# A change to a kernel

A Trainium2 kernel in Tile for eight cores. Each change is traced through the code before it is run; then its result is given, and at the end why.

## The inputs

From the reference program:

~~~python
D_MODEL = 1024
BATCH = 1
SEQ = 4096
DEPTH = 1
CHUNK = 64
Q_BLOCK = 128
FOX_HEADS = 8
FOX_HEAD_DIM = 64
FOX_WIDTH = FOX_HEADS * FOX_HEAD_DIM
RET_HEADS = 4
RET_HEAD_DIM = 128
RET_WIDTH = RET_HEADS * RET_HEAD_DIM
D_MIX = FOX_WIDTH + RET_WIDTH
SPLIT_SIZES = [FOX_WIDTH, FOX_WIDTH, FOX_WIDTH, FOX_WIDTH, FOX_HEADS, RET_WIDTH, RET_WIDTH, RET_WIDTH, RET_WIDTH]
D_IN = sum(SPLIT_SIZES)
ROPE_BASE = 10000.0
NORM_EPS = 1e-6
GN_EPS = 1e-5
kernel_name = "hybrid_fox_retention_block"
_drawn_inputs = setup_float32
def setup_float32(seed: int = 0) -> dict:
    key = jax.random.key(0)
    kx, kg1, kin, kfb, kout, kg2 = jax.random.split(key, 6)
    x = jax.random.normal(kx, (BATCH, SEQ, D_MODEL), jnp.float32)
    pre_norm_gain = 1.0 + 0.02 * jax.random.normal(kg1, (DEPTH, D_MODEL), jnp.float32)
    w_in = jax.random.normal(kin, (DEPTH, D_MODEL, D_IN), jnp.float32) * (D_MODEL ** -0.5)
    fox_forget_bias = jnp.linspace(1.0, 6.0, FOX_HEADS, dtype=jnp.float32)[None, :] + 0.01 * jax.random.normal(kfb, (DEPTH, FOX_HEADS), jnp.float32)
    w_out = jax.random.normal(kout, (DEPTH, D_MIX, D_MODEL), jnp.float32) * (D_MIX ** -0.5)
    post_norm_gain = 1.0 + 0.02 * jax.random.normal(kg2, (DEPTH, D_MODEL), jnp.float32)
    return {"x": x, "pre_norm_gain": pre_norm_gain, "w_in": w_in, "fox_forget_bias": fox_forget_bias, "w_out": w_out, "post_norm_gain": post_norm_gain}
def setup_float32(seed=0):
    import zlib
    import numpy as np
    out = dict(_drawn_inputs(seed))
    spreads = {}
    factors = {}
    for name, (base, spread) in spreads.items():
        noise = np.random.default_rng([zlib.crc32(name.encode()), seed]).standard_normal(out[name].shape)
        drawn = base * np.exp(spread * noise) if base else spread * noise
        out[name] = __import__('jax').numpy.asarray(drawn.astype(out[name].dtype))
    for name, factor in factors.items():
        out[name] = (out[name] * factor).astype(out[name].dtype)
    return out
def setup_inputs():
    return {k: jnp.asarray(v).astype(jnp.bfloat16) for k, v in setup_float32(0).items()}
~~~

## The kernel

This version passes the check below.

~~~python
import numpy as np
import ml_dtypes
import concourse.bass as bass
import concourse.tile as tile
from concourse import mybir
from concourse.libnrt import (
    PhysicalAddress,
    crosses_d2d,
    get_dma_mask_from_physical,
    logical_to_physical_core_id,
)
from concourse.kernels.custom_comms.mesh import (
    tile_mesh_allgather_device,
    tile_mesh_alltoall_device,
)
BF = mybir.dt.bfloat16
F32 = mybir.dt.float32
ACT = mybir.ActivationFunctionType
ALU = mybir.AluOpType
AX = mybir.AxisListType
GROUPS = [list(range(8))]
NP_BF = ml_dtypes.bfloat16
AXES = ("core_a", "core_b", "hbm")
VW = 68
def input_shard_spec():
    return {"x": (None, AXES, None)}
def _tables():
    lg = np.log1p(-np.exp(np.linspace(np.log(1.0 / 32), np.log(1.0 / 512), 4)))
    inv = 1.0 / (10000.0 ** (np.arange(64) / 64.0))
    ang = np.arange(4096)[:, None] * inv[None, :]
    cos, sin = np.cos(ang), np.sin(ang)
    rope = np.stack([cos, -sin, sin], 1).reshape(8, 4, 128, 3, 64).transpose(0, 2, 1, 3, 4)
    rope = np.ascontiguousarray(rope.reshape(8, 128, 768)).astype(NP_BF)
    i = np.arange(128)
    sc = 128.0 ** -0.5
    dec = np.zeros((128, 4, 4, 128))
    for h in range(4):
        for d in range(4):
            m = np.exp(lg[h] * np.abs(128 * d + i[None, :] - i[:, None]))
            if d == 0:
                m = m * ((i[:, None] // 64) <= (i[None, :] // 64))
            dec[:, h, d, :] = m * sc
    dec = dec.reshape(128, 2048).astype(NP_BF)
    loc = np.arange(512)
    qdec = np.exp(lg[:, None] * (loc[None, :] + 1.0))
    qdec = np.broadcast_to(qdec.reshape(1, 2048), (128, 2048)).astype(NP_BF)
    kdec = np.exp(lg[None, None, :] * (511.0 - (np.arange(4)[None, :, None] * 128 + i[:, None, None]))) * sc
    kdec = kdec.reshape(128, 16).astype(np.float32)
    wst = np.zeros((8, 8, 4))
    for r in range(8):
        for s in range(r):
            wst[r, s] = np.exp(lg * 512.0 * (r - 1 - s))
    wst = np.broadcast_to(wst.reshape(8, 1, 32), (8, 128, 32)).astype(np.float32)
    tri = (i[:, None] <= i[None, :]).astype(NP_BF)
    ident = np.eye(128).astype(NP_BF)
    neg = np.where(i[:, None] > i[None, :], -1e30, 0.0).astype(NP_BF)
    ones = np.ones((128, 128)).astype(NP_BF)
    blk = np.zeros((128, 2))
    blk[:64, 0] = 1
    blk[64:, 1] = 1
    cst = np.concatenate([tri, ident, neg, ones, blk.astype(NP_BF)], axis=1)
    return rope, dec, np.ascontiguousarray(qdec), kdec, np.ascontiguousarray(wst), cst
def kernel(tc, ins, outs):
    nc = tc.nc
    out = outs[0]
    rope_np, dec_np, qdec_np, kdec_np, wst_np, cst_np = _tables()
    rope_d = nc.inline_tensor(rope_np, name="ropetab")
    dec_d = nc.inline_tensor(dec_np, name="dectab")
    qdec_d = nc.inline_tensor(qdec_np, name="qdectab")
    kdec_d = nc.inline_tensor(kdec_np, name="kdectab")
    wst_d = nc.inline_tensor(wst_np, name="wsttab")
    cst_d = nc.inline_tensor(cst_np, name="csttab")
    x = ins["x"][0]
    w_in = ins["w_in"][0].rearrange("(k p) c -> p k c", p=128)
    w_out = ins["w_out"][0].rearrange("(k p) c -> p k c", p=128)
    pid = nc.sync.partition_id()
    from contextlib import ExitStack
    with ExitStack() as es:
        cp = es.enter_context(tc.sbuf_pool(name="const", bufs=1))
        wk = es.enter_context(tc.sbuf_pool(name="work", bufs=2))
        pp = es.enter_context(tc.sbuf_pool(name="pt", bufs=3))
        ps_s = es.enter_context(tc.psum_pool(name="ps_s", bufs=2))
        ps_a = es.enter_context(tc.psum_pool(name="ps_a", bufs=1))
        ps_g = es.enter_context(tc.psum_pool(name="ps_g", bufs=2))
        def T(name, shape, dt=BF, tag="", bufs=None):
            return cp.tile(shape, dt, name=name, tag=tag or name, bufs=bufs)
        xin = T("xin", [128, 4, 1024])
        cst = T("cst", [128, 514])
        g1b = T("g1b", [128, 1024])
        nc.scalar.dma_start(out=cst[:, 0:256], in_=cst_d[:, 0:256])
        for t in range(4):
            nc.sync.dma_start(out=xin[:, t, :], in_=x[t * 128:(t + 1) * 128, :])
        nc.scalar.dma_start(out=g1b[:], in_=ins["pre_norm_gain"][0:1, :].broadcast_to([128, 1024]))
        nc.scalar.dma_start(out=cst[:, 256:514], in_=cst_d[:, 256:514])
        tri, ident, neg, ones = cst[:, 0:128], cst[:, 128:256], cst[:, 256:384], cst[:, 384:512]
        def wload(name, c0, n, eng):
            t = T(name, [128, 8, n], tag="w" if n == 512 else "", bufs=4 if n == 512 else None)
            for k in ((0, 4), (4, 8)) if name == "wfv" else ((0, 8),):
                eng.dma_start(out=t[:, k[0]:k[1]], in_=w_in[:, k[0]:k[1], c0:c0 + n])
            return t
        wfv = wload("wfv", 1024, 512, nc.sync)
        wff = wload("wff", 2048, 8, nc.gpsimd)
        fbb = T("fbb", [128, 8])
        nc.gpsimd.dma_start(out=fbb[:], in_=ins["fox_forget_bias"][0:1, :].broadcast_to([128, 8]))
        wfk = wload("wfk", 512, 512, nc.sync)
        wfq = wload("wfq", 0, 512, nc.sync)
        wrk = wload("wrk", 2568, 512, nc.sync)
        rope = T("rope", [128, 4, 3, 64])
        nc.sync.dma_start(out=rope[:], in_=rope_d[bass.ds(pid, 1)].rearrange("o p (t c d) -> p (o t) c d", t=4, c=3))
        kdec = T("kdec", [128, 4, 4], F32)
        nc.sync.dma_start(out=kdec[:], in_=kdec_d[:, :].rearrange("p (t h) -> p t h", t=4))
        wst = T("wst", [128, 8, 4], F32)
        nc.sync.dma_start(out=wst[:], in_=wst_d[bass.ds(pid, 1)].rearrange("o p (r h) -> p (o r) h", r=8))
        wrv = wload("wrv", 3080, 512, nc.sync)
        wrq = wload("wrq", 2056, 512, nc.sync)
        dec = T("dec", [128, 4, 512])
        nc.sync.dma_start(out=dec[:], in_=dec_d[:, :].rearrange("p (h c) -> p h c", h=4))
        qdec = T("qdec", [128, 4, 512])
        nc.sync.dma_start(out=qdec[:], in_=qdec_d[:, :].rearrange("p (h c) -> p h c", h=4))
        wfz = wload("wfz", 1536, 512, nc.sync)
        wrz = wload("wrz", 3592, 512, nc.sync)
        wo = T("wo", [128, 8, 1024])
        nc.sync.dma_start(out=wo[:], in_=w_out)
        g2b = T("g2b", [128, 1024])
        nc.sync.dma_start(out=g2b[:], in_=ins["post_norm_gain"][0:1, :].broadcast_to([128, 1024]))
        mhalf = T("mhalf", [128, 16], F32)
        nc.vector.memset(mhalf[:], -0.5)
        def rsqrt(o, i, n):
            nc.gpsimd.tensor_tensor(out=o, in0=i, in1=mhalf[:, 0:n], op=ALU.pow)
        ENG = mybir.EngineType
        from collections import deque
        from itertools import chain
        es.enter_context(tc.manual_schedule(engines={ENG.PE, ENG.Activation, ENG.DVE, ENG.Pool}))
        xT = T("xT", [128, 8, 512])
        KT = T("KT", [128, 8, 512])
        QT = T("QT", [128, 8, 512])
        nc.gpsimd.memset(QT[64:128].rearrange("p r c -> p (r c)").bitcast(F32), 0.0)
        v_send = T("v_send", [128, 8, 4, VW], tag="vsz")
        one32 = T("one32", [128, 32], F32)
        nc.vector.memset(one32[:], 1.0)
        pf = ps_a.tile([128, 4, 8], F32, name="acc0")
        warm = T("warm", [128, 1], F32)
        nc.scalar.activation(warm[:], one32[:, 0:1], ACT.Square)
        ring = {"wide": True, "n": 0}
        def gtile(shape, dt=F32):
            ring["n"] += 1
            if ring["wide"] and ring["n"] % 2:
                return ps_s.tile(shape, dt, name="st")
            return ps_g.tile(shape, dt, name="g")
        def proj_mm(p, w, t, ks=range(8)):
            for k in ks:
                nc.tensor.matmul(p[:], lhsT=xT[:, k, t * 128:(t + 1) * 128], rhs=w[:, k, :], start=(k == 0), stop=(k == 7))
        def proj_nat(w, t):
            p = gtile([128, 512], F32)
            proj_mm(p, w, t)
            return p
        def norm_stat(t):
            ssq = wk.tile([128, 1], F32, name="ssq", bufs=4)
            if t != 1:
                sq = wk.tile([128, 1024], BF, name="y")
                nc.scalar.activation(sq[:], xin[:, t, :], ACT.Square, accum_out=ssq[:])
            else:
                sqv = wk.tile([128, 1024], BF, name="y")
                nc.vector.scalar_tensor_tensor(out=sqv[:], in0=xin[:, t, :], scalar=1.0, in1=xin[:, t, :], op0=ALU.mult, op1=ALU.mult, accum_out=ssq[:])
            return ssq
        def norm_rstd(ssq):
            ms = wk.tile([128, 1], F32, name="ms", bufs=4)
            nc.vector.tensor_scalar(ms[:], ssq[:], 1.0 / 1024, 1e-6, op0=ALU.mult, op1=ALU.add)
            rstd = wk.tile([128, 1], F32, name="rstd", bufs=4)
            rsqrt(rstd[:], ms[:], 1)
            return rstd
        def norm_scale(t, rstd):
            xs = wk.tile([128, 1024], BF, name="xs")
            nc.vector.scalar_tensor_tensor(out=xs[:], in0=xin[:, t, :], scalar=rstd[:], in1=g1b[:], op0=ALU.mult, op1=ALU.mult)
            return xs
        def norm_tr(t, xs):
            pt = gtile([128, 8, 128], BF)
            for k in range(8):
                nc.tensor.transpose(pt[:, k, :], xs[:, k * 128:(k + 1) * 128], ident)
            nc.scalar.copy(out=xT[:, :, t * 128:(t + 1) * 128], in_=pt[:])
        def v_tile(t):
            for k in range(8):
                nc.tensor.matmul(pf[:, t, :], lhsT=xT[:, k, t * 128:(t + 1) * 128], rhs=wff[:, k, :], start=(k == 0), stop=(k == 7), skip_group_check=True)
            p = proj_nat(wfv, t)
            nc.vector.tensor_copy(out=v_send[:, :, t, 0:64], in_=p[:].rearrange("p (h d) -> p h d", h=8))
        sqs = [norm_stat(t) for t in (0, 1, 2, 3)]
        rstds = [norm_rstd(q) for q in sqs[:2]]
        xs0 = norm_scale(0, rstds[0])
        xs1 = norm_scale(1, rstds[1])
        rstds += [norm_rstd(q) for q in sqs[2:]]
        norm_tr(0, xs0)
        norm_tr(1, xs1)
        xs2 = norm_scale(2, rstds[2])
        v_tile(0)
        norm_tr(2, xs2)
        xs3 = norm_scale(3, rstds[3])
        norm_tr(3, xs3)
        nc.gpsimd.memset(v_send[:, :, :, 64:VW], 2.0)
        nc.gpsimd.memset(KT[64:128].rearrange("p r c -> p (r c)").bitcast(F32), 0.0)
        nc.gpsimd.memset(KT[64:66, :, :], 1.0)
        for t in range(1, 4):
            v_tile(t)
        fl = T("fl", [128, 4, 8], F32)
        nc.vector.tensor_tensor(out=fl[:], in0=pf[:], in1=fbb[:].unsqueeze(1).broadcast_to([128, 4, 8]), op=ALU.add)
        fa = T("fa", [128, 32], F32)
        flf = fl[:].rearrange("p t h -> p (t h)")
        nc.scalar.activation(fa[:], flf, ACT.Abs)
        fe = T("fe", [128, 32], F32)
        nc.scalar.activation(fe[:], fa[:], ACT.Exp, scale=-1.0)
        fln = T("fln", [128, 32], F32)
        nc.scalar.activation(fln[:], fe[:], ACT.Ln, bias=1.0)
        logf = T("logf", [128, 4, 8], F32)
        nc.vector.scalar_tensor_tensor(out=logf[:].rearrange("p t h -> p (t h)"), in0=flf, scalar=0.0, in1=fln[:], op0=ALU.min, op1=ALU.subtract)
        lf_th = logf[:].rearrange("p t h -> p h t")
        nc.vector.tensor_copy(out=v_send[:, :, :, 65], in_=lf_th)
        nc.vector.tensor_tensor(out=v_send[:, :, :, 66], in0=lf_th, in1=v_send[:, :, :, 65], op=ALU.subtract)
        Vr = T("Vr", [128, 32, VW])
        tile_mesh_alltoall_device(tc, Vr[:].rearrange("p (r t) c -> p r (t c)", r=8), v_send[:].rearrange("p r t c -> p r (t c)"), replica_groups=GROUPS)
        for which, w in ((1, wfk), (0, wfq)):
            qk_send = T(f"qk_send{which}", [64, 8, 512], tag="big", bufs=2)
            for m in range(4):
                p = gtile([128, 512], F32)
                for k in range(8):
                    nc.tensor.matmul(p[:], lhsT=w[:, k, m * 128:(m + 1) * 128], rhs=xT[:, k, :], start=(k == 0), stop=(k == 7))
                sc = 1.0 if which else 0.125
                nc.scalar.activation(qk_send[:, 2 * m, :], p[0:64, :], ACT.Copy, scale=sc)
                nc.vector.tensor_scalar(qk_send[:, 2 * m + 1, :], p[64:128, :], sc, None, op0=ALU.mult)
            tile_mesh_alltoall_device(tc, (KT if which else QT)[0:64], qk_send[:], replica_groups=GROUPS)
        qT = T("qT", [128, 4, 512])
        kT = T("kT", [128, 4, 512])
        kd = T("kd", [128, 4, 512], tag="kdz")
        rv = T("rv", [128, 4, 512])
        def rope_mul(which, t, p):
            pb = wk.tile([128, 4, 2, 64], BF, name="pb", tag="th")
            nc.scalar.copy(out=pb[:].rearrange("p h c d -> p (h c d)"), in_=p[:])
            a = wk.tile([128, 4, 2, 64], BF, name="rota")
            bb = wk.tile([128, 4, 2, 64], BF, name="rotb")
            nc.vector.tensor_tensor(out=a[:].rearrange("p h c d -> p (h c) d"), in0=pb[:].rearrange("p h c d -> p (h c) d"), in1=rope[:, t, 0:1, :].broadcast_to([128, 8, 64]), op=ALU.mult)
            for c in range(2):
                nc.vector.tensor_tensor(out=bb[:, :, c, :], in0=pb[:, :, 1 - c, :], in1=rope[:, t, 1 + c:2 + c, :].broadcast_to([128, 4, 64]), op=ALU.mult)
            rot = wk.tile([128, 512], BF, name="rot")
            nc.vector.tensor_tensor(out=rot[:], in0=a[:].rearrange("p h c d -> p (h c d)"), in1=bb[:].rearrange("p h c d -> p (h c d)"), op=ALU.add)
            if which:
                for h in range(4):
                    nc.vector.tensor_scalar(kd[:, t, h * 128:(h + 1) * 128], rot[:, h * 128:(h + 1) * 128], kdec[:, t, h:h + 1], None, op0=ALU.mult)
            return rot
        def ret_tr(which, t, rot, eng):
            pt = gtile([128, 4, 128], BF)
            for h in range(4):
                nc.tensor.transpose(pt[:, h, :], rot[:, h * 128:(h + 1) * 128], ident)
            dst = (kT if which else qT)[:, :, t * 128:(t + 1) * 128]
            if eng == "act":
                nc.scalar.copy(out=dst, in_=pt[:])
            else:
                nc.vector.tensor_copy(out=dst, in_=pt[:])
        pn = ps_a.tile([128, 3, 32], F32, name="acc0")
        hl = T("hl", [128, 2, 32])
        rows = T("rows", [64, 128])
        negc = T("negc", [128, 32], F32)
        cg = T("cg", [128, 32], F32)
        def c_mm():
            pc = gtile([128, 2, 32], F32)
            for a, m in ((0, tri), (1, ones)):
                for c in (65, 66):
                    nc.tensor.matmul(pc[:, a, :], lhsT=m, rhs=Vr[:, :, c], start=(c == 65), stop=(c == 66), skip_group_check=True)
            cc = T("cc", [128, 2, 32], F32)
            nc.vector.tensor_copy(out=cc[:], in_=pc[:])
            incl = T("incl", [128, 32], F32)
            nc.vector.tensor_tensor_scan(out=incl[:], data0=one32[:], data1=cc[:, 1, :], initial=0.0, op0=ALU.mult, op1=ALU.add)
            nc.vector.tensor_tensor(out=cg[:], in0=incl[:], in1=cc[:, 1, :], op=ALU.subtract)
            nc.vector.tensor_tensor(out=cg[:], in0=cg[:], in1=cc[:, 0, :], op=ALU.add)
            nc.vector.tensor_scalar(negc[:], cg[:], -1.0, None, op0=ALU.mult)
        def qk_prod(r):
            prod = wk.tile([64, 2, 512], BF, name="xs")
            nc.vector.tensor_tensor(out=prod[:], in0=QT[0:64, r:r + 2, :], in1=KT[0:64, r:r + 2, :], op=ALU.mult)
            return prod
        def qk_norm_mm(col, r, prod):
            for i in range(8):
                nc.tensor.matmul(pn[:, col, 4 * r + i:4 * r + i + 1], lhsT=prod[:, i // 4, (i % 4) * 128:(i % 4 + 1) * 128], rhs=ones[0:64, 0:1], start=True, stop=True, skip_group_check=True)
        def r_rows():
            rr = T("rr", [128, 32], F32)
            nc.vector.tensor_tensor(out=rr[:], in0=cg[:], in1=pn[:, 0, :], op=ALU.subtract)
            nc.vector.tensor_copy(out=hl[:, 0, :], in_=rr[:])
            nc.vector.tensor_tensor(out=hl[:, 1, :], in0=rr[:], in1=hl[:, 0, :], op=ALU.subtract)
        def r_put():
            pr = gtile([64, 128], BF)
            nc.tensor.transpose(pr[:], hl[:].rearrange("p a j -> p (a j)"), ident)
            nc.vector.tensor_copy(out=rows[:], in_=pr[:])
            for a in range(2):
                nc.sync.dma_start(
                    out=QT[64 + a:65 + a].rearrange("o r (t i) -> o (r t) i", t=4),
                    in_=rows[32 * a:32 * a + 32, :])
        e_all = T("e_all", [128, 8, 512], tag="w", bufs=4)
        prev = None
        for t in range(4):
            rot = rope_mul(1, t, proj_nat(wrk, t))
            if prev is not None:
                ret_tr(1, t - 1, prev, "dve")
            prev = rot
            p = proj_nat(wrv, t)
            nc.scalar.copy(out=rv[:, t, :], in_=p[:])
        pe = ps_a.tile([128, 4, 128], F32, name="acc1")
        def e_mm():
            for h in range(4):
                for t in range(4):
                    nc.tensor.matmul(pe[:, h, :], lhsT=kd[:, t, h * 128:(h + 1) * 128], rhs=rv[:, t, h * 128:(h + 1) * 128], start=(t == 0), stop=(t == 3), skip_group_check=True)
            e_send = T("e_send", [128, 512])
            nc.scalar.copy(out=e_send[:], in_=pe[:].rearrange("p h d -> p (h d)"))
            tile_mesh_allgather_device(tc, e_all[:], e_send[:], "R p f -> S p R f", replica_groups=GROUPS)
        p = proj_nat(wrq, 0)
        ret_tr(1, 3, prev, "act")
        e_mm()
        rot = rope_mul(0, 0, p)
        c_mm()
        p = proj_nat(wrq, 1)
        ret_tr(0, 0, rot, "act")
        pr0 = qk_prod(0)
        pr2 = qk_prod(2)
        qk_norm_mm(0, 0, pr0)
        qk_norm_mm(0, 2, pr2)
        pr4 = qk_prod(4)
        pr6 = qk_prod(6)
        rot = rope_mul(0, 1, p)
        p = proj_nat(wrq, 2)
        qk_norm_mm(0, 4, pr4)
        qk_norm_mm(0, 6, pr6)
        r_rows()
        ret_tr(0, 1, rot, "act")
        rot = rope_mul(0, 2, p)
        r_put()
        p = proj_nat(wrq, 3)
        ret_tr(0, 2, rot, "act")
        rot3 = rope_mul(0, 3, p)
        o_recvs = [None] * 4
        def units(b):
            us, room = [], [0, 0]
            for j in range(32):
                rj, tj = divmod(j, 4)
                rm = rj if tj <= b else rj + 1
                if rm > 7:
                    continue
                if rm < 4:
                    us.append([(j, rm, 0)])
                    continue
                n = 8 - rm
                bank = next((k for k in range(2) if room[k] >= n), None)
                if bank is None:
                    us.append([])
                    room, bank = [4, 4], 0
                c0 = 4 * bank + 4 - room[bank]
                us[-1].append((j, rm, c0 - rm))
                room[bank] -= n
            return us
        def attention(b):
            acc0 = ps_a.tile([128, 4, 65], F32, name="acc0")
            acc1 = ps_a.tile([128, 4, 65], F32, name="acc1")
            accs = (acc0, acc1)
            pend = []
            def av(unit, P):
                for j, rm, sh in unit:
                    for r in range(rm, 8):
                        c0 = (r + sh) * 128
                        nc.tensor.matmul(accs[r // 4][:, r % 4, :], lhsT=P[:, c0:c0 + 128], rhs=Vr[:, j, 0:65], start=(j == 0 and r % 4 == 0), stop=(j == 4 * r + b), skip_group_check=True)
            def qk(unit):
                st = ps_s.tile([128, 1024], F32, name="st")
                P = pp.tile([128, 1024], BF, name="P")
                for j, rm, sh in unit:
                    rj, tj = divmod(j, 4)
                    lhs = KT[:, rj, tj * 128:(tj + 1) * 128]
                    for hf in range(2):
                        r0, r1 = max(rm, 4 * hf), 4 * hf + 4
                        if r0 >= r1:
                            continue
                        diag = tj == b and r0 <= rj < r1
                        nc.tensor.matmul(st[:, (r0 + sh) * 128:(r1 + sh) * 128], lhsT=lhs, rhs=QT[:, r0:r1, b * 128:(b + 1) * 128], start=True, stop=not diag, skip_group_check=True)
                        if diag:
                            nc.tensor.matmul(st[:, (rj + sh) * 128:(rj + sh + 1) * 128], lhsT=ident, rhs=neg, start=False, stop=True, skip_group_check=True)
                for j, rm, sh in unit:
                    c0, c1 = (rm + sh) * 128, (8 + sh) * 128
                    nc.scalar.activation(P[:, c0:c1], st[:, c0:c1], ACT.Exp, bias=negc[:, j:j + 1])
                return P
            for u in units(b):
                P = qk(u)
                pend.append((u, P))
                if len(pend) > 2:
                    av(*pend.pop(0))
                n = sum(8 - rm for _, rm, _ in u)
                yield n * 102, n * 107 + 60 * len(u)
            for i, a in enumerate(pend):
                yield 600, 1000
                av(*a)
            o_send = wk.tile([128, 8, 64], BF, name="o_send")
            for hf in range(2):
                rec = wk.tile([128, 4], F32, name="rec")
                nc.vector.reciprocal(rec[:], accs[hf][:, :, 64])
                nc.vector.tensor_tensor(out=o_send[:, 4 * hf:4 * hf + 4, :], in0=accs[hf][:, :, 0:64], in1=rec[:].unsqueeze(2).broadcast_to([128, 4, 64]), op=ALU.mult)
            o_recv = T(f"o_recv{b}", [128, 8, 64])
            tile_mesh_alltoall_device(tc, o_recv[:], o_send[:], replica_groups=GROUPS)
            o_recvs[b] = o_recv
        szr = T("szr", [128, 4, 512], tag="kdz")
        szf = T("szf", [128, 4, 512], tag="vsz")
        mixT = T("mixT", [128, 8, 512], tag="w", bufs=4)
        scd = T("scd", [128, 4, 1280], tag="p12")
        soff = (0, 512, 896, 1152)
        qg = T("qg", [128, 4, 512])
        ew = e_all
        def gate(w, g, t):
            p = gtile([128, 512], F32)
            for k in (0, 2, 4):
                proj_mm(p, w, t, range(k, k + 2))
                yield ("mid", 525)
            proj_mm(p, w, t, range(6, 8))
            th = wk.tile([128, 512], BF, name="th", tag="th")
            nc.scalar.activation(th[:], p[:], ACT.Tanh, scale=0.5)
            nc.vector.scalar_tensor_tensor(out=g[:, t, :], in0=th[:], scalar=1.0, in1=p[:], op0=ALU.add, op1=ALU.mult)
            yield 525
        def to_mixT(src, e0, t):
            pt = gtile([128, 4, 128], BF)
            for h in range(4):
                nc.tensor.transpose(pt[:, h, :], src[:, h * 128:(h + 1) * 128], ident)
            nc.vector.tensor_copy(out=mixT[:, e0:e0 + 4, t * 128:(t + 1) * 128], in_=pt[:])
        def ret_out(t, res):
            p = gtile([128, 4, 128], F32)
            for h in range(4):
                for a in range(t + 1):
                    nc.tensor.matmul(p[:, h, :], lhsT=scd[:, h, soff[a] + (t - a) * 128:soff[a] + (t - a + 1) * 128], rhs=rv[:, a, h * 128:(h + 1) * 128], start=(a == 0), stop=False, skip_group_check=True)
                nc.tensor.matmul(p[:, h, :], lhsT=qg[:, h, t * 128:(t + 1) * 128], rhs=ew[:, 0, h * 128:(h + 1) * 128], start=False, stop=True, skip_group_check=True)
                if h < 3:
                    yield ("mid", (t + 2) * 66)
            oret = wk.tile([128, 4, 128], F32, name="oret")
            nc.vector.tensor_copy(out=oret[:], in_=p[:])
            yield (t + 2) * 66
            st6 = wk.tile([128, 4, 6], F32, name="st6")
            mv = wk.tile([128, 4, 2], F32, name="mv")
            for h in range(4):
                nc.vector.bn_stats(st6[:, h, :], oret[:, h, :])
            for h in range(4):
                nc.vector.bn_aggr(mv[:, h, :], st6[:, h, :])
            ve = wk.tile([128, 4], F32, name="ve")
            nc.vector.tensor_scalar(ve[:], mv[:, :, 1], 4.0, 4e-5, op0=ALU.mult, op1=ALU.add)
            rs = wk.tile([128, 4], F32, name="rs")
            rsqrt(rs[:], ve[:], 4)
            yield ("lag", 2500)
            on = wk.tile([128, 512], BF, name="on")
            for h in range(4):
                nc.vector.tensor_scalar(on[:, h * 128:(h + 1) * 128], oret[:, h, :], mv[:, h, 0:1], rs[:, h:h + 1], op0=ALU.subtract, op1=ALU.mult)
            mr = wk.tile([128, 512], BF, name="mr")
            nc.vector.tensor_tensor(out=mr[:], in0=on[:], in1=szr[:, t, :], op=ALU.mult)
            res.append(mr)
            yield 0
        ov = out[0].rearrange("(r t p) d -> t p r d", r=8, t=4)
        def gather_y(t, y, s):
            w = s.stop - s.start
            y_all = T("y_all", [128, 7, w], tag="big", bufs=2)
            with tc.collective(replica_groups=GROUPS, shared_outs=[y_all[:]], sems=2, alternate_barrier_sems=True) as cc:
                for arm in tc.SwitchCoreId([ENG.Pool, ENG.SP], n=128):
                    rank = arm.logical % 8
                    base = arm.logical - rank
                    phys = [logical_to_physical_core_id(base + r, arm.node_id_4) for r in range(8)]
                    adr = [PhysicalAddress.from_phys(p, node_id=arm.node_id_4) for p in phys]
                    mask = [get_dma_mask_from_physical(p, phys[0]) for p in phys]
                    far = [int(crosses_d2d(a.pnc, adr[0].pnc)) for a in adr]
                    if rank == 0:
                        nc.sync.dma_start(out=ov[t][:, 0, s], in_=y[:, s])
                        cc.wait_entry_barrier(synchronizes=[y_all[:]])
                        for grp in range(2):
                            cores = [r for r in range(1, 8) if far[r] == grp]
                            if not cores:
                                continue
                            runs = []
                            for r in cores:
                                if runs and runs[-1][1] == r:
                                    runs[-1][1] = r + 1
                                else:
                                    runs.append([r, r + 1])
                            cc.wait_inc(cc.sems[grp], sum(bin(mask[r]).count("1") for r in cores), acquire=[y_all[:, a - 1:e - 1] for a, e in runs])
                            for a, e in runs:
                                nc.sync.dma_start(out=ov[t][:, a:e, s], in_=y_all[:, a - 1:e - 1])
                    else:
                        cc.remote_dma(y_all[:, rank - 1, :], y[:, s], remote_sem=cc.sems[far[rank]], pid=adr[0].pnc, routing_id=adr[0].rid, dma_engine_mask=mask[rank])
        def out_tile(t):
            last = t == 3
            mf = wk.tile([128, 512], BF, name="mf", bufs=1)
            p0 = [gtile([128, 512], F32) for _ in range(2)] if last else None
            def half(p, n, es):
                for e in es:
                    nc.tensor.matmul(p[:], lhsT=mixT[:, e, t * 128:(t + 1) * 128], rhs=wo[:, e, n * 512:(n + 1) * 512], start=(e == 4), stop=(e == 3))
            if last:
                for n in range(2):
                    half(p0[n], n, (4, 5, 6, 7))
            nc.vector.tensor_tensor(out=mf[:], in0=o_recvs[t][:].rearrange("p h d -> p (h d)"), in1=szf[:, t, :], op=ALU.mult)
            if not last:
                yield ("lag", 2000)
            to_mixT(mf, 0, t)
            yield ("lag", 260 if last else 1500)
            ph = []
            ss2 = wk.tile([128, 2], F32, name="ss2")
            y = wk.tile([128, 1024], BF, name="y")
            for n in range(2):
                if last:
                    p = p0[n]
                else:
                    p = gtile([128, 512], F32)
                    for es in ((4, 5), (6, 7), (0, 1)):
                        half(p, n, es)
                        yield ("mid", 525)
                half(p, n, (0, 1, 2, 3) if last else (2, 3))
                s = slice(n * 512, (n + 1) * 512)
                nc.scalar.activation(y[:, s], p[:], ACT.Square, accum_out=ss2[:, n:n + 1])
                yt = wk.tile([128, 512], F32, name="yt")
                nc.vector.tensor_tensor(out=yt[:], in0=p[:], in1=g2b[:, s], op=ALU.mult)
                ph.append(yt)
                yield 525
            ms = wk.tile([128, 1], F32, name="ms", bufs=4)
            nc.vector.tensor_tensor(out=ms[:], in0=ss2[:, 0:1], in1=ss2[:, 1:2], op=ALU.add)
            nc.vector.tensor_scalar(ms[:], ms[:], 1.0 / 1024, 1e-6, op0=ALU.mult, op1=ALU.add)
            rstd = wk.tile([128, 1], F32, name="rstd", bufs=4)
            rsqrt(rstd[:], ms[:], 1)
            if not last:
                yield ("lag", 2500)
            for n in range(2):
                s = slice(n * 512, (n + 1) * 512)
                nc.vector.scalar_tensor_tensor(out=y[:, s], in0=ph[n][:], scalar=rstd[:], in1=xin[:, t, s], op0=ALU.mult, op1=ALU.add)
                if last:
                    gather_y(t, y, s)
            if not last:
                gather_y(t, y, slice(0, 1024))
        def scores():
            for h in range(4):
                nc.vector.tensor_tensor(out=qg[:, h], in0=qT[:, h], in1=qdec[:, h], op=ALU.mult)
                for a in range(4):
                    n = (4 - a) * 128
                    p = gtile([128, 512], F32)
                    nc.tensor.matmul(p[:, 0:n], lhsT=kT[:, h, a * 128:(a + 1) * 128], rhs=qT[:, h, a * 128:512], start=True, stop=True)
                    nc.vector.tensor_tensor(out=scd[:, h, soff[a]:soff[a] + n], in0=p[:, 0:n], in1=dec[:, h, 0:n], op=ALU.mult)
                    yield n / 1.95
        def state_in():
            for c in range(4):
                r2 = slice(2 * c, 2 * c + 2)
                nc.gpsimd.tensor_tensor(out=ew[:, r2].rearrange("p r (h d) -> p (r h) d", h=4), in0=e_all[:, r2].rearrange("p r (h d) -> p (r h) d", h=4), in1=wst[:, r2].rearrange("p r h -> p (r h)").unsqueeze(2).broadcast_to([128, 8, 128]), op=ALU.mult)
            for n in (4, 2, 1):
                nc.gpsimd.tensor_tensor(out=ew[:, 0:n, :], in0=ew[:, 0:n, :], in1=ew[:, n:2 * n, :], op=ALU.add)
        def weave(main, side):
            for d in main:
                yield d if isinstance(d, tuple) else ("mid", d)
                e = next(side, None)
                if e is not None:
                    yield ("mid", e)
            yield from side
        sched = {"now": 0.0, "budget": 0.0, "mid": None, "mixed": set()}
        main, ready = deque(), []
        def ret_task(t):
            mr = []
            yield from ret_out(t, mr)
            yield ("lag", 3500)
            to_mixT(mr[0], 4, t)
            sched["mixed"].add(t)
            yield 260
        def first_tr():
            ret_tr(0, 3, rot3, "dve")
            yield 260
        main.extend([
            gate(wrz, szr, 0),
            first_tr(),
            weave(chain(gate(wfz, szf, 0), gate(wrz, szr, 1), gate(wfz, szf, 1), gate(wrz, szr, 2)), scores()),
            ret_task(0),
            gate(wfz, szf, 2),
            ret_task(1),
            gate(wrz, szr, 3),
            ret_task(2),
            gate(wfz, szf, 3),
            ret_task(3),
        ])
        def pick():
            if sched["mid"]:
                return sched["mid"]
            for i, (at, task) in enumerate(ready):
                if at <= sched["now"]:
                    return ready.pop(i)[1]
            return main.popleft() if main else None
        def pump(drain=False):
            while sched["budget"] > 0 or drain:
                task = pick()
                if task is None:
                    if drain and ready:
                        sched["now"] = min(at for at, _ in ready)
                        continue
                    return
                d = next(task, None)
                sched["mid"] = None
                if d is None:
                    continue
                kind, ns = d if isinstance(d, tuple) else ("go", d)
                if kind == "lag":
                    ready.append((sched["now"] + ns, task))
                    continue
                sched["budget"] -= ns
                sched["now"] += ns
                if kind == "mid":
                    sched["mid"] = task
                else:
                    main.appendleft(task)
        RATIO = 0.55
        state_in()
        sched["budget"] = 3500.0
        pump()
        ring["wide"] = False
        sent = {}
        for b in range(4):
            for pe_ns, act_ns in attention(b):
                fill = max(RATIO * pe_ns, act_ns - pe_ns)
                for t in [t for t, at in sent.items() if sched["now"] - at > 17000 and t in sched["mixed"]]:
                    del sent[t]
                    ready.insert(0, (0.0, out_tile(t)))
                sched["budget"] += fill
                sched["now"] += pe_ns
                pump()
            if b < 3:
                sent[b] = sched["now"]
        ring["wide"] = True
        for t in list(sent):
            ready.append((0.0, out_tile(t)))
        pump(drain=True)
        for _ in out_tile(3):
            pass
~~~

## The check

Each version is built for the chip and then run in the instruction-level simulator with its race detector on. The run must end, and the outputs must be finite and agree with the reference within bounds. A version can fail by a data race, a semaphore race, a deadlock, NaN or inf, wrong values, a read of memory that it has not written, or a refusal by the build. The simulator fills memory that was never written with NaN and refuses most reads of bytes that still belong to an earlier tile. Tile gives a tile its slot at its first write; tiles of one tag take their slots in the order in which the code first writes them, while other ready work may be reordered; a deadlock over slots is found when the kernel is built. The race detector takes semaphore waits and drains, with what follows from them, as order. Queue order serves between TensorE's matmuls and transposes, except in the row-tile case below; on another engine it does not order a compute instruction's write after an earlier compute instruction's read, whatever the distance. It also counts as data races, when nothing orders them, two engines on one PSUM bank and 32-partition quadrant, reads included; two matmuls from different row tiles of one tiling mode into one bank and quadrant; and two Pool instructions in which different Q7 cores both read or both write the same 16 partitions, the cores being counted from each operand's start partition. A wait on an engine's compute instruction covers its earlier compute instructions. Most reads of SBUF or PSUM bytes last written under another tensor's name are refused, padding included.

## Change 1, to the kernel above

~~~diff
--- before.py
+++ after.py
@@ -128,6 +128,8 @@
         def rsqrt(o, i, n):
             nc.gpsimd.tensor_tensor(out=o, in0=i, in1=mhalf[:, 0:n], op=ALU.pow)
         ENG = mybir.EngineType
+        I32 = mybir.dt.int32
+        LIMIT = 60.0
         from collections import deque
         from itertools import chain
         es.enter_context(tc.manual_schedule(engines={ENG.PE, ENG.Activation, ENG.DVE, ENG.Pool}))
@@ -282,23 +284,40 @@
             nc.vector.tensor_tensor(out=rr[:], in0=cg[:], in1=pn[:, 0, :], op=ALU.subtract)
             nc.vector.tensor_copy(out=hl[:, 0, :], in_=rr[:])
             nc.vector.tensor_tensor(out=hl[:, 1, :], in0=rr[:], in1=hl[:, 0, :], op=ALU.subtract)
-        def r_put():
+        def r_put(dst):
             pr = gtile([64, 128], BF)
             nc.tensor.transpose(pr[:], hl[:].rearrange("p a j -> p (a j)"), ident)
             nc.vector.tensor_copy(out=rows[:], in_=pr[:])
             for a in range(2):
                 nc.sync.dma_start(
-                    out=QT[64 + a:65 + a].rearrange("o r (t i) -> o (r t) i", t=4),
+                    out=dst[64 + a:65 + a].rearrange("o r (t i) -> o (r t) i", t=4),
                     in_=rows[32 * a:32 * a + 32, :])
         e_all = T("e_all", [128, 8, 512], tag="w", bufs=4)
+        def sq_piece(i):
+            src = (KT if i < 4 else QT)[0:64, 2 * (i % 4):2 * (i % 4) + 2, :]
+            t = wk.tile([64, 2, 512], BF, name="sqp", tag="y")
+            nc.scalar.activation(t[:], src, ACT.Square)
+            return t
+        def sq_mm(i, t):
+            qk_norm_mm(2 if i < 4 else 1, 2 * (i % 4), t)
         prev = None
+        sqt = {}
         for t in range(4):
-            rot = rope_mul(1, t, proj_nat(wrk, t))
+            p = proj_nat(wrk, t)
+            if t == 3:
+                sq_mm(1, sqt.pop(1))
+            rot = rope_mul(1, t, p)
+            if t > 1:
+                sqt[2 * t - 4] = sq_piece(2 * t - 4)
             if prev is not None:
                 ret_tr(1, t - 1, prev, "dve")
             prev = rot
             p = proj_nat(wrv, t)
+            if t > 1:
+                sq_mm(2 * t - 4, sqt.pop(2 * t - 4))
             nc.scalar.copy(out=rv[:, t, :], in_=p[:])
+            if t > 1:
+                sqt[2 * t - 3] = sq_piece(2 * t - 3)
         pe = ps_a.tile([128, 4, 128], F32, name="acc1")
         def e_mm():
             for h in range(4):
@@ -308,14 +327,19 @@
             nc.scalar.copy(out=e_send[:], in_=pe[:].rearrange("p h d -> p (h d)"))
             tile_mesh_allgather_device(tc, e_all[:], e_send[:], "R p f -> S p R f", replica_groups=GROUPS)
         p = proj_nat(wrq, 0)
+        sq_mm(3, sqt.pop(3))
         ret_tr(1, 3, prev, "act")
         e_mm()
         rot = rope_mul(0, 0, p)
+        sqt[4], sqt[5] = sq_piece(4), sq_piece(5)
         c_mm()
+        pr0 = qk_prod(0)
+        pr2 = qk_prod(2)
         p = proj_nat(wrq, 1)
         ret_tr(0, 0, rot, "act")
-        pr0 = qk_prod(0)
-        pr2 = qk_prod(2)
+        sq_mm(4, sqt.pop(4))
+        sq_mm(5, sqt.pop(5))
+        sqt[6], sqt[7] = sq_piece(6), sq_piece(7)
         qk_norm_mm(0, 0, pr0)
         qk_norm_mm(0, 2, pr2)
         pr4 = qk_prod(4)
@@ -324,13 +348,47 @@
         p = proj_nat(wrq, 2)
         qk_norm_mm(0, 4, pr4)
         qk_norm_mm(0, 6, pr6)
+        sq_mm(6, sqt.pop(6))
+        sq_mm(7, sqt.pop(7))
         r_rows()
+        nm = T("nm", [128, 2])
+        nc.vector.tensor_reduce(out=nm[:], in_=pn[:, 1:3, :], op=ALU.max, axis=AX.X)
         ret_tr(0, 1, rot, "act")
         rot = rope_mul(0, 2, p)
-        r_put()
+        r_put(QT)
         p = proj_nat(wrq, 3)
+        pm = gtile([1, 2, 128], F32)
+        for c in range(2):
+            nc.tensor.matmul(pm[:, c, :], lhsT=nm[:, c:c + 1], rhs=ident, start=True, stop=True, skip_group_check=True)
+        mm = T("mm", [1, 4], F32)
+        nc.vector.tensor_reduce(out=mm[:, 0:2], in_=pm[:], op=ALU.max, axis=AX.X)
+        nc.vector.tensor_tensor(out=mm[:, 2:3], in0=mm[:, 0:1], in1=mm[:, 1:2], op=ALU.mult)
+        unsafe = T("unsafe", [1, 1], I32)
+        nc.vector.tensor_scalar(unsafe[:], mm[:, 2:3], (0.5 * LIMIT) ** 2, None, op0=ALU.is_gt)
         ret_tr(0, 2, rot, "act")
         rot3 = rope_mul(0, 3, p)
+        def true_max():
+            nc.vector.tensor_copy(out=hl[:, 0, :], in_=negc[:])
+            nc.vector.tensor_tensor(out=hl[:, 1, :], in0=negc[:], in1=hl[:, 0, :], op=ALU.subtract)
+            r_put(KT)
+            nc.vector.memset(QT[64:66], 1.0)
+            rr = T("rrm", [128, 32], F32)
+            for jq in range(32):
+                r, t = divmod(jq, 4)
+                mx = wk.tile([128, 8], F32, name="mx")
+                for rk in range(r + 1):
+                    n = 512 if rk < r else (t + 1) * 128
+                    p = gtile([128, 512], F32)
+                    nc.tensor.matmul(p[:, 0:n], lhsT=QT[:, r, t * 128:(t + 1) * 128], rhs=KT[:, rk, 0:n], start=True, stop=rk < r, skip_group_check=True)
+                    if rk == r:
+                        nc.tensor.matmul(p[:, n - 128:n], lhsT=neg, rhs=ident, start=False, stop=True, skip_group_check=True)
+                    nc.vector.tensor_reduce(out=mx[:, rk:rk + 1], in_=p[:, 0:n], op=ALU.max, axis=AX.X)
+                nc.vector.tensor_reduce(out=rr[:, jq:jq + 1], in_=mx[:, 0:r + 1], op=ALU.max, axis=AX.X)
+            nc.vector.tensor_scalar(rr[:], rr[:], -1.0, None, op0=ALU.mult)
+            nc.vector.tensor_copy(out=hl[:, 0, :], in_=rr[:])
+            nc.vector.tensor_tensor(out=hl[:, 1, :], in0=rr[:], in1=hl[:, 0, :], op=ALU.subtract)
+            r_put(QT)
+            nc.vector.memset(KT[64:66], 1.0)
         o_recvs = [None] * 4
         def units(b):
             us, room = [], [0, 0]
@@ -561,8 +619,9 @@
             yield 260
         main.extend([
             gate(wrz, szr, 0),
+            gate(wfz, szf, 0),
             first_tr(),
-            weave(chain(gate(wfz, szf, 0), gate(wrz, szr, 1), gate(wfz, szf, 1), gate(wrz, szr, 2)), scores()),
+            weave(chain(gate(wrz, szr, 1), gate(wfz, szf, 1), gate(wrz, szr, 2)), scores()),
             ret_task(0),
             gate(wfz, szf, 2),
             ret_task(1),
@@ -602,8 +661,10 @@
                     main.appendleft(task)
         RATIO = 0.55
         state_in()
-        sched["budget"] = 3500.0
+        sched["budget"] = 4400.0
         pump()
+        with tc.If(nc.values_load(unsafe[0:1, 0:1], min_val=0, max_val=1) > 0):
+            true_max()
         ring["wide"] = False
         sent = {}
         for b in range(4):
~~~

### Trace

1. The hunks in order.
- `I32`, `LIMIT = 60.0`: Python names only.
- `r_put(dst)`: the destination of the two row DMAs becomes a parameter.
- `sq_piece`, `sq_mm`: new bf16 tiles `sqp` under work tag "y"; matmuls into `pn` columns 1 and 2 (tag "acc0").
- K/V loop and q loop: eight `sq_piece`/`sq_mm` pairs are interleaved; `qk_prod(0)` and `qk_prod(2)` move before `proj_nat(wrq, 1)`.
- `nm`, `pm`, `mm`, `unsafe`: reductions to one int32 flag; `pm` is one more `gtile`.
- `true_max`: alternative row computation, called under `tc.If`; new tiles `mx`, `rrm`.
- Schedule: `gate(wfz, szf, 0)` goes ahead of `first_tr()`; budget 3500 becomes 4400.

2. Is every byte of `pn[:, 1:3, :]` written before `nm` reads it? `sq_mm(i)` calls `qk_norm_mm(2 if i < 4 else 1, 2 * (i % 4), t)`, which writes columns `4*r .. 4*r+7` for r = 0, 2, 4, 6: 0-7, 8-15, 16-23, 24-31. Pieces: t=2 creates 0, consumes 0, creates 1; t=3 consumes 1, creates and consumes 2, creates 3. `sq_mm(3)` follows `proj_nat(wrq, 0)`. Pieces 4 and 5 follow `rope_mul(0, 0, p)`; 6 and 7 follow `proj_nat(wrq, 1)` and are consumed before `r_rows()`. All 64 columns are written, and every `pop` finds its key.

3. `pn` uses start=True for every matmul in one bank. The Trainium skill's PSUM page says that clears has_written bits over the bank, not data. Each matmul here is a complete group of one, so nothing later accumulates onto a cleared column. `pn` is first written earlier now, at t=2; `pf` of the same tag was last read by the `fl` addition, emitted long before.

4. Can tag "y" (2 slots) jam? Most alive at once is two: 4 with 5, then 6 with 7. `sq_mm(4)` and `sq_mm(5)` are emitted before pieces 6 and 7 are written. On ACT, piece 6 waits for PE matmuls whose inputs are earlier ACT work, so no cycle forms. Tag "xs": `pr0`, `pr2` are read before `pr4`, `pr6` are written. Closed.

5. Could ACT waiting for KT or QT stall its own core's send? `sq_piece(0)` reads `KT[0:64]` after both all-to-alls were emitted, and the ACT copies into `qk_send` stand earlier in the stream. `sq_piece(4)` needs QT, likewise sent earlier. No send on any core depends on these squares.

6. The flag: `pm` is [1, 2, 128] F32, 1 KiB in one partition, in a slot of "st" or "g". `lhsT=nm[:, c:c+1]` (bf16, K=128, M=1) against `ident` gives the column transposed, 128 values. TensorE's operands are both bf16 in SBUF. `mm[:, 0:2]` is written by the reduce, `mm[:, 2:3]` by the product; column 3 is neither written nor read. `unsafe` is int32 in SBUF, written by VectorE before the load reads exactly that element. `nm` is bf16, but its reduction is a max, which picks rather than accumulates.

7. PSUM slots around `pm`: `p` of `wrq` 3 is live, `pm` takes the other tag, and the `pt` of `ret_tr(0, 2)` takes `p`'s tag. Two slots per tag hold them. `pm` ends at the reduction, which needs only PE work already issued.

8. Does the pump leave a half-filled PSUM tile open across the If? Gate 1 yields 525 four times: 4400 - 2100 = 2300. Gate 2: 2300 - 2100 = 200. `first_tr` yields 260: -60, and the loop stops with `sched["mid"]` None. Both gates had issued their last reads before their last yield, and `ret_tr(0, 3, rot3, "dve")` is complete. With 3500 a weave would have been entered; with 4400 and the moved gate no `gtile` spans the branch. `szf` (tag "vsz") follows `v_send`, whose all-to-all is far earlier. `scores()` needs `qT`, and still follows `first_tr()`.

9. Is the branch taken? q carries the 0.125 factor: |q|² is about 1, at most near 2 over 4096 rows; |k|² is about 64, at most near 120. The product is near 240 against `(0.5 * LIMIT) ** 2` = 900. The branch is skipped on these inputs, leaving the old `r_put(QT)` rows in use.

10. The body must still build. `r_put(KT)` writes hi/lo of `negc` to rows 64-65, and QT rows become 1, so the product is q·k - c. `lhsT=neg, rhs=ident` gives neg[n, m], which masks keys n > m: right orientation. First trip jq=0: rk=0, n=128, mask over 0:128. Middle jq=17: r=4, t=1, rk 0..3 with n=512, rk=4 with n=256, mask on 128:256. Last: n=512, mask on 384:512. `mx` columns 0..r are all written before their reduce. At most 512 fp32 columns keep one bank. The memsets start at partition 64 in SBUF. Restored rows then match the layout `attention` expects. Each `p` ends at its reduce, so slots recycle inside the block.

11. Space, in padded bytes. Const: xin through the weights and `g2b`, `mhalf` 72640; xT, KT, QT 24576; vsz 4352; small F32 vectors 800; Vr 4352; big 2 x 14336 = 28672; qT, kT, kdz, rv 16384; hl to rr 1152; e_send 1024; scd 10240; qg 4096; o_recv 4096: 172384. Work 32640, pt 6144: 211168. New: nm, mm, unsafe 96, rrm 128, mx 64: 211456. The usable space is about 212,800, so about 1,350 remain. Any buffer inside the collective helpers is not printed; the growth is 288 bytes.

12. How `values_load` and `tc.If` behave under `manual_schedule` is not printed; no printed line shows a conflict. The dependencies on `unsafe`, `hl`, `rows`, QT and KT go through named tiles, so Tile places their waits.

13. Weighing: no certain fault was found. The riskiest new access is the int32 `unsafe` load steering every engine into a branch. Its ordering follows from the tracked write, and budget 4400 ending at -60 keeps PSUM clean across it. The remaining risk is a build refusal around the branch or the tight SBUF. The forecast is that the version passes.

Verdict before the run: it passes the check (chance of passing: 75 in 100).

### Result

The version passed the check.

## Why change 1 passed

A near version deadlocked:

~~~text
concourse.bass_interp.DeadlockException: Deadlock detected!
Tile st_930 (needed by I-927, BassTileConditionalBlock from kernel.py::665) is waiting for a slot of tag 'st' (without tag= or offset=, a tile's tag is its name) of pool 'ps_s' (bufs=2); only 1 of that tag's slots is held (by st_904), but this control-flow block can't start until as many are free as its body uses.
If the tiles on a line above must be live at the same time, raise bufs= for their tag or give some of them another tag.
Core 0, ins I-1478, InstMatmult from kernel.py::433 deadlocked waiting for instruction I-1473, InstMemset from kernel.py::391 to complete in instruction I-1478
[cut]
~~~

From that version to this one:

~~~diff
--- before.py
+++ after.py
@@ -620,6 +620,7 @@
         main.extend([
             gate(wrz, szr, 0),
+            gate(wfz, szf, 0),
             first_tr(),
-            weave(chain(gate(wfz, szf, 0), gate(wrz, szr, 1), gate(wfz, szf, 1), gate(wrz, szr, 2)), scores()),
+            weave(chain(gate(wrz, szr, 1), gate(wfz, szf, 1), gate(wrz, szr, 2)), scores()),
             ret_task(0),
             gate(wfz, szf, 2),
@@ -661,5 +662,5 @@
         RATIO = 0.55
         state_in()
-        sched["budget"] = 3500.0
+        sched["budget"] = 4400.0
         pump()
         with tc.If(nc.values_load(unsafe[0:1, 0:1], min_val=0, max_val=1) > 0):
~~~

The easiest place to break is the PSUM state at `tc.If`. `true_max` draws `gtile` while `ring["wide"]` is still true, so its body uses "st" slots. The rule comes from the message: the control-flow block "can't start until as many are free as its body uses".

In the near version the budget runs 3500 - 2100 (first gate) - 260 (`first_tr`) = 1140. The weave then takes 525, 512/1.95 ≈ 263 and 525, ending near -173. `pump` returns with `gate(wfz, szf, 0)` suspended: k 0 to 3 are in its `p`, while k 4 to 7 and both reads are emitted only after the If. That `p` is the 41st `gtile` drawn, an odd count, so its tag is "st"; every other "st" tile is finished there, so it is the st_904 of the message. The block waits although only this one of the two slots is held, and the slot's release lies behind the block.

In this version the second gate stands alone ahead of `first_tr()`: 4400 - 2100 - 2100 = 200, then 200 - 260 = -60. Each gate's last yield follows its Tanh and its `scalar_tensor_tensor`, and `first_tr` yields after its copy out of PSUM. No `gtile` is half-used at the branch. The moved gate and `sched["budget"] = 4400.0` work together. The simulator's pass says nothing about the chip.

The trace in hindsight. Step 8 decided it: it counted 200 and -60 and saw that 3500, in the old order of `main`, enters the weave. It did not state why an open tile is fatal; the message supplies that.

Step 5 is false in "No send on any core depends on these squares": the `e_send` copy is emitted on ACT behind pieces 0 to 3, and the attention sends come after a branch whose flag is computed from the squares. Its closure still holds, because the `qk_send` copies and the KT and QT exchanges are emitted before any square.

Steps 11 and 12 left helper buffers and `values_load` under `manual_schedule` open; the pass settles both for this build. Step 9 rests on estimated norms; whether the branch was taken is not printed, so `true_max` may not have run.

To carry over. When a Tile `If` is inserted into generator-driven work, count the budget down to the branch and check that no PSUM tile of a tag its body uses is still awaiting instructions emitted after it.
